# A change to a kernel

A Trainium2 kernel in Tile. Each change is traced through the code before it is run; then its result is given, and at the end why.

## The inputs

From the reference program:

~~~python
D_MODEL = 1024
BATCH = 1
SEQ = 512
DEPTH = 2
N_HEADS = 16
HEAD_DIM = D_MODEL // N_HEADS
HD = N_HEADS * HEAD_DIM
D_FF = ((8 * D_MODEL + 3 * 256 - 1) // (3 * 256)) * 256
PLE_DIM = 256
BLOCK_Q = 128
N_A = DEPTH // 2
N_B = DEPTH - N_A
EPS = 1e-6
kernel_name = 'yoco_stickbreak_fox_hybrid'
_drawn_inputs = setup_inputs
def setup_inputs(seed: int = 0) -> dict:
    key = jax.random.key(seed)
    ks = jax.random.split(key, 20)
    f32 = jnp.float32
    def w(k, shape, fan_in, extra=1.0):
        return jax.random.normal(k, shape, f32) * (fan_in ** -0.5) * extra
    def gain(k, shape):
        return 1.0 + 0.05 * jax.random.normal(k, shape, f32)
    res_scale = (2.0 * DEPTH) ** -0.5
    return {
        'x': jax.random.normal(ks[0], (BATCH, SEQ, D_MODEL), f32),
        'p': jax.random.normal(ks[1], (DEPTH, BATCH, SEQ, PLE_DIM), f32),
        'attn_norm_g': gain(ks[2], (DEPTH, D_MODEL)),
        'sb_w_qkv': w(ks[3], (N_A, D_MODEL, 3 * HD), D_MODEL),
        'sb_w_o': w(ks[4], (N_A, HD, D_MODEL), HD, res_scale),
        'shared_norm_g': gain(ks[5], (D_MODEL,)),
        'shared_w_kvf': w(ks[6], (D_MODEL, 2 * HD + N_HEADS), D_MODEL),
        'shared_b_f': 0.1 * jax.random.normal(ks[7], (N_HEADS,), f32),
        'shared_k_norm_g': gain(ks[8], (HEAD_DIM,)),
        'fox_w_q': w(ks[9], (N_B, D_MODEL, HD), D_MODEL),
        'fox_q_norm_g': gain(ks[10], (N_B, HEAD_DIM)),
        'fox_w_o': w(ks[11], (N_B, HD, D_MODEL), HD, res_scale),
        'ffn_norm_g': gain(ks[12], (DEPTH, D_MODEL)),
        'ffn_w_gu': w(ks[13], (DEPTH, D_MODEL, 2 * D_FF), D_MODEL),
        'ffn_w_d': w(ks[14], (DEPTH, D_FF, D_MODEL), D_FF, res_scale),
        'ple_norm_g': gain(ks[15], (DEPTH, D_MODEL)),
        'ple_w_gate': w(ks[16], (DEPTH, D_MODEL, D_MODEL), D_MODEL),
        'ple_w_proj': w(ks[17], (DEPTH, PLE_DIM, D_MODEL), PLE_DIM, res_scale),
    }
def setup_inputs(seed=0):
    import zlib
    import numpy as np
    out = dict(_drawn_inputs(seed))
    spreads = {}
    factors = {'attn_norm_g': 2.671,
     'shared_norm_g': 3.205,
     'shared_b_f': 5.806,
     'shared_k_norm_g': 8.0,
     'fox_q_norm_g': 6.839,
     'ple_norm_g': 8.0}
    for name, (base, spread) in spreads.items():
        noise = np.random.default_rng([zlib.crc32(name.encode()), seed]).standard_normal(out[name].shape)
        drawn = base * np.exp(spread * noise) if base else spread * noise
        out[name] = __import__('jax').numpy.asarray(drawn.astype(out[name].dtype))
    for name, factor in factors.items():
        out[name] = (out[name] * factor).astype(out[name].dtype)
    return out
~~~

## The kernel

This version passes the check below.

~~~python
from contextlib import ExitStack, nullcontext
import numpy as np
import concourse.bass as bass
import concourse.tile as tile
from concourse import mybir
from concourse.masks import make_identity
from concourse._compat import with_exitstack
F32 = mybir.dt.float32
F32R = mybir.dt.float32r
AF = mybir.ActivationFunctionType
ALU = mybir.AluOpType
PSUM = bass.MemoryType.PSUM
P = 128
S = 512
ND = 8
NF = 22
NH = 16
NP = 8
EPS = 1e-6
EXPLN = "natural_log_exp_and_others"
LASTS = [(0, 384), (384, 128)]
FULL = [(0, 512)]
G_ATTN = (0, 32)
G_FFN = (8, 40)
G_PLE = (16, 48)
G_SHARED = 24
C_KG, C_QG, C_BF = 56, 57, 58
NG = 60
WO_SPLIT = 4
I32 = mybir.dt.int32
BF16 = mybir.dt.bfloat16
def run(steps):
    while True:
        try:
            next(steps)
        except StopIteration as e:
            return e.value
class Filler:
    def __init__(self):
        self.queue = []
    def add(self, name, steps):
        self.queue.append((name, steps))
    def pump(self, n):
        while n > 0 and self.queue:
            try:
                next(self.queue[0][1])
                n -= 1
            except StopIteration:
                self.queue.pop(0)
                n -= 1
    def finish(self, name):
        while any(q[0] == name for q in self.queue):
            self.pump(1)
    def drain(self):
        while self.queue:
            self.pump(1)
@with_exitstack
def trunk(ctx, tc, xT, pT, small, wf, wall, out, dump=None):
    nc = tc.nc
    dump = dump or {}
    const = ctx.enter_context(tc.tile_pool(name="const", bufs=1))
    res = ctx.enter_context(tc.tile_pool(name="res", bufs=1))
    wpool = ctx.enter_context(tc.tile_pool(name="wpool", bufs=3))
    tp = ctx.enter_context(tc.tile_pool(name="tp", bufs=4))
    ppool = {}
    dpool = ctx.enter_context(tc.tile_pool(name="dpool", bufs=1, space=bass.MemoryType.DRAM))
    sm = const.tile([P, NG], F32, name="sm")
    nc.sync.dma_start(sm, small)
    h = []
    for k in range(ND):
        h.append(res.tile([P, S], F32, name=f"h{k}", tag=f"h{k}"))
    ident = const.tile([P, P], F32, name="ident")
    make_identity(nc, ident)
    identb = const.tile([P, P], BF16, name="identb")
    nc.vector.tensor_copy(identb, ident)
    masks = []
    for i, (op, fill) in enumerate(((ALU.is_gt, -1.0e30), (ALU.is_ge, 1.0e30))):
        mf = tp.tile([P, S], F32, name="mf", tag="ta")
        nc.gpsimd.memset(mf[:, :P], 0.0)
        nc.gpsimd.affine_select(out=mf[:, :P], in_=mf[:, :P], pattern=[[1, P]], compare_op=op,
                                fill=fill, base=0, channel_multiplier=-1)
        mb = const.tile([P, P], BF16, name=f"mask{i}")
        nc.vector.tensor_copy(mb, mf[:, :P])
        masks.append(mb)
    one = const.tile([P, 1], F32, name="one")
    nc.vector.memset(one, 1.0)
    gq8 = const.tile([P, 1], F32, name="gq8")
    nc.vector.tensor_scalar_mul(gq8, sm[:, C_QG:C_QG + 1], -0.125)
    def table(name):
        tc.keep_in_program_order(nc.scalar.preload_act_table_set(name))
    def minus(out, a, b):
        nc.vector.tensor_tensor(out, a, b.bitcast(F32), ALU.subtract)
    raws, units = {}, {}
    gains = {}
    state = {"unit": 0, "block": 0, "low": "vector"}
    NU = wall.shape[0]
    def fetch(u):
        raws[u] = wpool.tile([P, 1024], F32, name=f"raw{u}", tag="raw", bufs=2)
        nc.sync.dma_start(raws[u], wall[u])
    def load_unit(u):
        if u not in raws:
            fetch(u)
        raw = raws.pop(u)
        wh = wpool.tile([P, 1024], F32R, name=f"wh{u}", tag="wh", bufs=WBUFS)
        wl = wpool.tile([P, 1024], F32R, name=f"wl{u}", tag="wl", bufs=WBUFS)
        if u in gains:
            c0, nk = gains[u]
            n = 1024 // nk
            for k in range(nk):
                c, g = slice(k * n, (k + 1) * n), sm[:, c0 + k:c0 + k + 1]
                nc.scalar.activation(wh[:, c], raw[:, c], AF.Copy, scale=g)
                nc.vector.scalar_tensor_tensor(wl[:, c], raw[:, c], g, wh[:, c].bitcast(F32),
                                               ALU.mult, ALU.subtract)
        else:
            nc.scalar.copy(wh, raw)
            if state["low"] == "dma":
                nc.scalar.activation(wl, raw, AF.Copy, scale=-1.0)
                nc.gpsimd.dma_start(wl, wall[u], accum_op=ALU.add)
            else:
                minus(wl, raw, wh)
        units[u] = (wh, wl)
    def block(b, nb=1):
        u = b // 8
        while state["unit"] <= min(u + AHEAD, NU - 1):
            load_unit(state["unit"])
            state["unit"] += 1
        wh, wl = units[u]
        c = (b % 8) * P
        return wh[:, c:c + nb * P], wl[:, c:c + nb * P]
    def take(n):
        b = state["block"]
        state["block"] = b + n
        return b
    bh = [res.tile([P, ND, S], F32R, name=f"bh{i}", tag=f"bh{i}") for i in range(2)]
    bl = [res.tile([P, ND, S], F32R, name=f"bl{i}", tag=f"bl{i}") for i in range(2)]
    acc = res.tile([P, S], F32, name="acc")
    def emit_x(k, buf, gcol, square=True, c0=0, cn=S):
        c = slice(c0, c0 + cn)
        xh, xl, x = bh[buf][:, k, c], bl[buf][:, k, c], h[k][:, c]
        if gcol is None:
            nc.scalar.copy(xh, x)
            minus(xl, x, xh)
        else:
            g = sm[:, gcol + k:gcol + k + 1]
            nc.scalar.activation(xh, x, AF.Copy, scale=g)
            nc.vector.scalar_tensor_tensor(xl, x, g, xh.bitcast(F32), ALU.mult, ALU.subtract)
        if square:
            add_square(k, c0, cn)
    def add_square(k, c0=0, cn=S):
        c = slice(c0, c0 + cn)
        if k == 0:
            nc.scalar.activation(acc[:, c], h[k][:, c], AF.Square)
        else:
            sq = tp.tile([P, S], F32, name="sq", tag="ta")
            nc.scalar.activation(sq[:, :cn], h[k][:, c], AF.Square)
            nc.vector.tensor_tensor(acc[:, c], acc[:, c], sq[:, :cn], ALU.add)
    def newton(m, n, i):
        r = tp.tile([P, n], F32, name="r", tag=f"r{i}")
        u = tp.tile([P, n], F32, name="u", tag=f"u{i}")
        nc.vector.tensor_single_scalar(u.bitcast(I32), m.bitcast(I32), 1, op=ALU.arith_shift_right)
        nc.vector.tensor_scalar(r.bitcast(I32), u.bitcast(I32), -1.0, float(0x5F3759DF),
                                op0=ALU.mult, op1=ALU.add)
        for _ in range(3):
            nc.vector.tensor_tensor(u, r, r, ALU.mult)
            nc.vector.scalar_tensor_tensor(u, u, -0.5, m, ALU.mult, ALU.mult)
            nc.vector.scalar_tensor_tensor(r, u, 1.5, r, ALU.add, ALU.mult)
        return r
    def pin(mm, first):
        if first:
            tc.keep_in_program_order(mm)
    def norm_sums(pool=None, tag="d"):
        ps = (pool or ppool["d"]).tile([P, S], F32, name="ssq", tag=tag)
        for j in range(4):
            pin(nc.tensor.matmul(ps[:, j:j + 1], acc[:, j * P:(j + 1) * P], one, start=True, stop=True),
                j == 0)
        m = tp.tile([P, 4], F32, name="m", tag="m")
        nc.vector.tensor_scalar(m, ps[:, :4], 1.0 / 1024, EPS, op0=ALU.mult, op1=ALU.add)
        return m, newton(m, 4, 4)
    def norm_spread(r, pool, tag):
        pb = pool.tile([P, S], F32, name="pb", tag=tag)
        for j in range(4):
            pin(nc.tensor.matmul(pb[:, j * P:(j + 1) * P], r[:, j:j + 1].to_broadcast([P, P]), ident,
                                 start=True, stop=True), j == 0)
        rb = tp.tile([P, S], F32, name="rb", tag="rb", bufs=1)
        nc.scalar.copy(rb, pb)
        return rb
    def norm_bounce(r):
        row = dpool.tile([4, P], F32, name="row", tag="row", bufs=2)
        nc.sync.dma_start(row.rearrange("j p -> p j"), r)
        rb = tp.tile([P, S], F32, name="rb", tag="rb", bufs=1)
        nc.sync.dma_start(rb, row.rearrange("j p -> (j p)").unsqueeze(0).to_broadcast([P, S]))
        return rb
    def mm3(ps, wblk, xh, xl, first, last):
        wh, wl = wblk
        nc.tensor.matmul(ps, wh, xh, start=first, stop=False)
        nc.tensor.matmul(ps, wh, xl, start=False, stop=False)
        nc.tensor.matmul(ps, wl, xh, start=False, stop=last)
    def dense_steps(b0, xs, c0=0, cn=S):
        ps = ppool["d"].tile([P, S], F32, name="ps", tag="d")
        for i, (xh, xl) in enumerate(xs):
            mm3(ps[:, :cn], block(b0 + i), xh[:, c0:c0 + cn], xl[:, c0:c0 + cn],
                i == 0, i == len(xs) - 1)
            if i < len(xs) - 1:
                yield
        return ps
    def dense(*args):
        return run(dense_steps(*args))
    def operand(buf, ks=range(ND)):
        return [(bh[buf][:, k, :], bl[buf][:, k, :]) for k in ks]
    def grow(n, ps, c0=0, cn=S):
        nc.vector.tensor_tensor(h[n][:, c0:c0 + cn], h[n][:, c0:c0 + cn], ps[:, :cn], ALU.add)
    def ffn(layer, buf, g_next):
        last = layer == 1
        with tc.tile_pool(name=f"pf{layer}", bufs=8, space=PSUM, reuse_waits="tile") as ppool["d"], \
                tc.tile_pool(name=f"ffn{layer}", bufs=1, reuse_waits="tile") as fp, \
                tc.tile_pool(name=f"fft{layer}", bufs=2, reuse_waits="tile") as ft:
            NO = NF - ND
            eh = fp.tile([P, NO, S], F32R, name="eh")
            el = fp.tile([P, NO, S], F32R, name="el")
            acts = operand(1 - buf) + [(eh[:, f, :], el[:, f, :]) for f in range(NO)]
            xs = operand(buf)
            table("silu_and_others")
            rb = None
            waiting = []
            def gated():
                f, g, u = waiting.pop(0)
                s = ft.tile([P, S], F32, name="s", tag="s")
                nc.vector.tensor_tensor(s, g, rb, ALU.mult)
                nc.scalar.activation(s, s, AF.Silu)
                nc.vector.tensor_tensor(s, s, u, ALU.mult)
                nc.vector.tensor_tensor(s, s, rb, ALU.mult)
                ah, al = acts[f]
                nc.scalar.copy(ah, s)
                minus(al, s, ah)
            for f in range(NF):
                g = dense(take(8), xs)
                u = dense(take(8), xs)
                waiting.append((f, g, u))
                if f == 0:
                    m, r = norm_sums()
                elif f == 1:
                    rb = norm_bounce(r)
                    gated()
                    gated()
                else:
                    gated()
            table("sigmoid_and_others")
            pf = ft.tile([P, 2, S], F32, name="pf", tag="pf", bufs=1)
            ph = ft.tile([P, 2, S], F32R, name="ph", tag="ph", bufs=1)
            pl = ft.tile([P, 2, S], F32R, name="pl", tag="pl", bufs=1)
            nc.sync.dma_start(pf, pT[layer].rearrange("p (k s) -> p k s", k=2))
            nc.scalar.copy(ph, pf)
            minus(pl, pf, ph)
            for n in range(ND):
                grow(n, dense(take(NF), acts))
                emit_x(n, buf, G_PLE[layer])
            dumph(f"h_ffn{layer}")
            px = [(ph[:, k, :], pl[:, k, :]) for k in range(2)]
            tiles = [(n, 0, S) for n in range(ND)]
            tiles[-1:] = [(ND - 1, c0, cn) for c0, cn in LASTS]
            def gate():
                n, c0, cn, pp, pg = waiting.pop(0)
                s = ft.tile([P, S], F32, name="s", tag="s")
                nc.vector.tensor_tensor(s[:, :cn], pg[:, :cn], rb[:, c0:c0 + cn], ALU.mult)
                nc.scalar.activation(s[:, :cn], s[:, :cn], AF.Sigmoid)
                nc.vector.tensor_tensor(s[:, :cn], s[:, :cn], pp[:, :cn], ALU.mult)
                grow(n, s, c0, cn)
                if last:
                    nc.sync.dma_start(out[:, n * S + c0:n * S + c0 + cn], h[n][:, c0:c0 + cn])
                else:
                    emit_x(n, 1 - buf, g_next, True, c0, cn)
            blocks = [take(10) for n in range(ND)]
            for i, (n, c0, cn) in enumerate(tiles):
                if i == 0:
                    pp = dense(blocks[n], px, c0, cn)
                pg = dense(blocks[n] + 2, xs, c0, cn)
                if i > 0:
                    pp = dense(blocks[n], px, c0, cn)
                waiting.append((n, c0, cn, pp, pg))
                if i == 0:
                    m, r = norm_sums()
                elif i == 1:
                    rb = norm_bounce(r)
                    gate()
                    gate()
                else:
                    gate()
            dumph(f"h_ple{layer}")
    def dumph(name):
        if name in dump:
            for k in range(ND):
                nc.sync.dma_start(dump[name][:, k * S:(k + 1) * S], h[k])
    def attention(layer, buf):
        stick = layer == 0
        mask = masks[layer]
        xs = operand(buf)
        with tc.tile_pool(name=f"pa{layer}", bufs=1, space=PSUM, reuse_waits="tile") as pa, \
                tc.tile_pool(name=f"pz{layer}", bufs=ZB[layer], space=PSUM, reuse_waits="tile") as pz, \
                tc.tile_pool(name=f"pd{layer}", bufs=3, space=PSUM, reuse_waits="tile") as ppool["d"], \
                tc.tile_pool(name=f"at1{layer}", bufs=1, reuse_waits="tile") as a1, \
                tc.tile_pool(name=f"at2{layer}", bufs=2, reuse_waits="tile") as a2:
            w3h = a1.tile([P, 512], F32R, name="w3h")
            w3l = a1.tile([P, 512], F32R, name="w3l")
            w2h = a1.tile([P, 640], F32R, name="w2h")
            w2l = a1.tile([P, 640], F32R, name="w2l")
            w1h = a1.tile([P, 256], F32R, name="w1h")
            w1l = a1.tile([P, 256], F32R, name="w1l")
            nc.gpsimd.memset(w2h[:, 512:640].bitcast(F32), 0.0)
            nc.gpsimd.memset(w2l[:, 512:640].bitcast(F32), 0.0)
            vq = {}
            def by_token(xs, emit, halves=((0,), (1,))):
                b = take(16)
                for hs in halves:
                    pss = {t2: ppool["d"].tile([P, 2, 256], F32, name="psv", tag="d") for t2 in hs}
                    for k in range(ND):
                        wh, wl = block(b + 2 * k, 2)
                        for t2, ps in pss.items():
                            for st in range(2):
                                c = (t2 * 2 + st) * P
                                xh, xl = xs[k][0][:, c:c + P], xs[k][1][:, c:c + P]
                                first = k == 0 and st == 0
                                lastk = k == ND - 1 and st == 1
                                nc.tensor.matmul(ps[:, st], xh, wh, start=first, stop=False)
                                nc.tensor.matmul(ps[:, st], xh, wl, start=False, stop=False)
                                nc.tensor.matmul(ps[:, st], xl, wh, start=False, stop=lastk)
                        if k < ND - 1:
                            yield
                    for t2, ps in pss.items():
                        emit(t2 * 2, ps)
                    if hs[-1] == 0:
                        yield
            def value_tile(q):
                vq[q] = a2.tile([P, 4, 4, 2, 64], F32R, name="v", tag="v")
                return vq[q]
            def keep_values(v, r):
                def emit(t0, ps):
                    src = ps.rearrange("p s (a d) -> p s a d", a=4)
                    if r is None:
                        vh, vl = v[:, t0:t0 + 2, :, 0, :], v[:, t0:t0 + 2, :, 1, :]
                        nc.scalar.copy(vh, src)
                        minus(vl, src, vh)
                    else:
                        for st in range(2):
                            rc = r[:, t0 + st:t0 + st + 1]
                            vh, vl = v[:, t0 + st, :, 0, :], v[:, t0 + st, :, 1, :]
                            nc.scalar.activation(vh, src[:, st], AF.Copy, scale=rc)
                            nc.vector.scalar_tensor_tensor(vl, src[:, st], rc, vh.bitcast(F32),
                                                           ALU.mult, ALU.subtract)
                return emit
            def values(q, r):
                yield from by_token(xs, keep_values(value_tile(q), r))
            if stick:
                ys = operand(1 - buf)
                held = []
                run(by_token(ys, lambda t0, ps: held.append((t0, ps)), ((0, 1),)))
                m, r = norm_sums(pz, "z")
                keep = keep_values(value_tile(0), r)
                for t0, ps in held:
                    keep(t0, ps)
                v1 = by_token(ys, keep_values(value_tile(1), r))
                for _ in range(6):
                    next(v1)
                rb = norm_spread(r, pz, "z")
                run(v1)
                def normalise():
                    for k in range(ND):
                        y = tp.tile([P, S], F32, name="y", tag="ta")
                        nc.vector.scalar_tensor_tensor(
                            y, h[k], sm[:, G_ATTN[0] + k:G_ATTN[0] + k + 1], rb, ALU.mult, ALU.mult)
                        nc.scalar.copy(xs[k][0], y)
                        minus(xs[k][1], y, xs[k][0])
                        yield
                norm = normalise()
            oh, ol = bh[1 - buf], bl[1 - buf]
            if not stick:
                wfr = tp.tile([P, S], F32, name="wfr", tag="ta")
                nc.sync.dma_start(wfr[:, :P], wf)
                w3 = wfr[:, :P].rearrange("p (k n) -> p k n", k=8)
                nc.vector.tensor_tensor(
                    w3, w3, sm[:, G_SHARED:G_SHARED + 8].unsqueeze(2).to_broadcast([P, 8, 16]), ALU.mult)
                wfs = tp.tile([P, S], F32R, name="wfs", tag="ta")[:, :384].rearrange("p (k n) -> p k n", k=8)
                nc.gpsimd.memset(wfs.bitcast(F32), 0.0)
                nc.scalar.copy(wfs[:, :, :16], w3)
                minus(wfs[:, :, 32:48], w3, wfs[:, :, :16])
            def forget():
                fps = ppool["d"].tile([P, S], F32, name="fps", tag="d")
                for k in range(ND):
                    last = k == ND - 1
                    if not last:
                        nc.tensor.matmul(fps[:48], wfs[:, k, :], xs[k][0], start=k == 0, stop=False)
                    nc.tensor.matmul(fps[:16], wfs[:, k, :16], xs[k][1], start=False, stop=False)
                    if last:
                        nc.tensor.matmul(fps[:48], wfs[:, k, :], xs[k][0], start=False, stop=True)
                zf = tp.tile([P, S], F32, name="zf", tag="ta")
                nc.scalar.copy(zf[:16], fps[32:48])
                nc.vector.tensor_tensor(zf[:16], zf[:16], fps[:16], ALU.add)
                nc.vector.tensor_tensor(zf[:16], zf[:16], rb[:16], ALU.mult)
                nc.vector.tensor_scalar_add(zf[:16], zf[:16], sm[:16, C_BF:C_BF + 1])
                ef = tp.tile([P, S], F32, name="ef", tag="ta")
                nc.scalar.activation(ef[:16], zf[:16], AF.Abs)
                nc.scalar.activation(ef[:16], ef[:16], AF.Exp, scale=-1.0)
                nc.scalar.activation(ef[:16], ef[:16], AF.Ln, bias=1.0)
                nc.vector.scalar_tensor_tensor(zf[:16], zf[:16], 0.0, ef[:16], ALU.min, ALU.subtract)
                gex = tp.tile([P, S], F32, name="gex", tag="ta")[:16]
                nc.vector.tensor_tensor_scan(gex, zf[:16], zf[:16], 0.0, ALU.add, ALU.bypass)
                nc.vector.tensor_tensor(gex, zf[:16], gex, ALU.subtract)
                if "gex" in dump:
                    nc.sync.dma_start(dump["gex"], gex)
                gdram = dpool.tile([16, S], F32, name="gdram")
                nc.sync.dma_start(gdram, gex)
                return gdram
            dd = {}
            def put(p, qs, qsc, ks, ksc):
                qd = [a2.tile([P, S], F32R, name="qd", tag="qd", bufs=4) for _ in range(2)]
                kd = [a2.tile([P, S], F32R, name="kd", tag="kd", bufs=4) for _ in range(2)]
                ke = [a2.tile([P, S], F32R, name="ke", tag="ke", bufs=4) for _ in range(2)]
                mine = [slice(0, 64), slice(64, 128)]
                other = [slice(64, 128), slice(0, 64)]
                def sc(s, i):
                    return s if isinstance(s, float) else s[mine[i]]
                def split(hi, hp, lo, lp, x, scale):
                    for i in range(2):
                        nc.scalar.activation(hi[i][hp[i]], x[mine[i]], AF.Copy, scale=sc(scale, i))
                    for i in range(2):
                        nc.vector.scalar_tensor_tensor(lo[i][lp[i]], x[mine[i]], sc(scale, i),
                                                       hi[i][hp[i]].bitcast(F32), ALU.mult, ALU.subtract)
                def put_q(qs):
                    split(qd, mine, qd, other, qs, qsc)
                def put_k(ks):
                    split(ke, mine, kd, mine, ks, ksc)
                    for i in range(2):
                        for a, b in ((kd, ke), (ke, kd)):
                            nc.gpsimd.dma_start(a[i][other[i]].bitcast(F32), b[i][mine[i]].bitcast(F32))
                k = yield from ks
                put_k(k)
                yield
                q = yield from qs
                put_q(q)
                for i in range(2):
                    dd[2 * p + i] = (qd[i], kd[i], ke[i])
            def qk(p):
                kb, qb = take(8), take(8)
                yield from put(p, dense_steps(qb, xs), 0.125, dense_steps(kb, xs), 1.0)
            def raw_qk(p):
                kb, qb = take(8), take(8)
                def steps(b):
                    g = dense_steps(b, ys)
                    for i in range(ND):
                        try:
                            next(g)
                        except StopIteration as e:
                            ps = e.value
                        else:
                            if i % 4 == 2:
                                next(norm, None)
                            yield
                    t = tp.tile([P, S], F32, name="qk0", tag="ta")
                    nc.vector.tensor_tensor(t, ps, rb, ALU.mult)
                    next(norm, None)
                    return t
                yield from put(p, steps(qb), 0.125, steps(kb), 1.0)
                if p == RAW_PAIRS - 1:
                    run(norm)
            qn = {}
            tok = {"r": None}
            def group(g, before=None):
                for what in "qk":
                    t = a2.tile([P, 4, 256], F32, name="qn", tag="qn" + what, bufs=1)
                    qn[g, what] = t
                    def emit(t0, ps):
                        flat = ps.rearrange("p s (a d) -> p (s a) d", a=4)
                        sq = tp.tile([P, 8, 64], F32, name="sqn", tag="ta")
                        nc.scalar.activation(sq, flat, AF.Square)
                        mm = tp.tile([P, 8], F32, name="mm", tag="mm")
                        nc.vector.tensor_reduce(mm, sq, mybir.AxisListType.X, ALU.add)
                        m3 = mm.rearrange("p (s a) -> p s a", s=2)
                        nc.vector.scalar_tensor_tensor(
                            m3, m3, 1.0 / 64, tok["em"][:, t0:t0 + 2].unsqueeze(2).to_broadcast([P, 2, 4]),
                            ALU.mult, ALU.add)
                        r2 = tp.tile([P, 8], F32, name="r2", tag="r2")
                        u2 = tp.tile([P, 8], F32, name="u2", tag="u2")
                        nc.scalar.activation(r2, mm, AF.Ln)
                        nc.scalar.activation(r2, r2, AF.Exp, scale=-0.5)
                        nc.vector.tensor_tensor(u2, r2, r2, ALU.mult)
                        nc.vector.scalar_tensor_tensor(u2, u2, -0.5, mm, ALU.mult, ALU.mult)
                        nc.vector.scalar_tensor_tensor(r2, u2, 1.5, r2, ALU.add, ALU.mult)
                        nc.vector.tensor_tensor(
                            t[:, t0:t0 + 2].rearrange("p s (a d) -> p (s a) d", a=4), flat,
                            r2.unsqueeze(2).to_broadcast([P, 8, 64]), ALU.mult)
                    if what == "q" and before is not None:
                        held = []
                        yield from by_token(xs, lambda t0, ps: held.append((t0, ps)), ((0, 1),))
                        before()
                        for a in held:
                            emit(*a)
                    else:
                        yield from by_token(xs, emit)
                    if what == "q":
                        yield
            def expand(p):
                def turned(what):
                    def f():
                        ps = pz.tile([P, S], F32, name="qt", tag="n", bufs=1)
                        for st in range(4):
                            nc.tensor.transpose(ps[:, st * P:(st + 1) * P],
                                                qn[p // 2, what][:, st, (p % 2) * P:(p % 2 + 1) * P], ident)
                        return ps
                        yield
                    return f()
                yield from put(p, turned("q"), gq8, turned("k"), sm[:, C_KG:C_KG + 1])
            def scores(zt, c, n, d, j, s0):
                qd, kd, ke = d
                t = slice(j * P, (j + 1) * P)
                nc.tensor.matmul(zt[:, c:c + n], qd[:, t], ke[:, s0:s0 + n], start=True, stop=False)
                nc.tensor.matmul(zt[:, c:c + n], qd[:, t], kd[:, s0:s0 + n], start=False, stop=False)
                cm = c + j * P - s0
                nc.tensor.matmul(zt[:, cm:cm + P], identb, mask, start=False, stop=True)
            TILES = [[(0, 0, 512)], [(1, 0, 384)], [(2, 0, 256), (3, 256, 128)]]
            ww = {}
            def front(hd):
                d = dd.pop(hd)
                ws = {}
                if not stick:
                    gb = a2.tile([P, S], F32, name="gb", tag="gb")
                    nc.gpsimd.dma_start(gb, gdram[hd:hd + 1, :].to_broadcast([P, S]))
                for ti, segs in enumerate(TILES):
                    n = sum(sg[2] for sg in segs)
                    z = pz.tile([P, S], F32, name="z", tag="z")
                    if ti == 2:
                        scores(z, 128, 256, d, 3, 256)
                    scores(z, 0, segs[0][2], d, segs[0][0], segs[0][0] * P)
                    z = z[:, :n]
                    w = a2.tile([P, S], F32, name="w", tag="w", bufs=WB[layer])
                    if stick:
                        e = tp.tile([P, S], F32, name="e", tag="ta")
                        nc.scalar.activation(e[:, :n], z, AF.Sigmoid, scale=-1.0)
                        nc.scalar.activation(w[:, :n], z, AF.Sigmoid)
                        for j, c, m in segs:
                            nc.vector.tensor_tensor_scan(e[:, c:c + m], e[:, c:c + m], e[:, c:c + m], 1.0,
                                                         ALU.mult, ALU.bypass)
                            nc.vector.tensor_tensor(w[:, c + 1:c + m], w[:, c + 1:c + m],
                                                    e[:, c:c + m - 1], ALU.mult)
                    else:
                        mx = a2.tile([P, 4], F32, name="mx", tag="mx", bufs=4)
                        ns = len(segs)
                        for si, (j, c, m) in enumerate(segs):
                            nc.vector.tensor_tensor_reduce(
                                w[:, c:c + m], z[:, c:c + m], gb[:, j * P:], 1.0, 3.0e38,
                                ALU.add, ALU.min, mx[:, si:si + 1])
                        for si, (j, c, m) in enumerate(segs):
                            nc.scalar.activation(w[:, c:c + m], w[:, c:c + m], AF.Exp, scale=-1.0,
                                                 bias=mx[:, si:si + 1], accum_out=mx[:, 2 + si:3 + si])
                        nc.vector.reciprocal(mx[:, 2:2 + ns], mx[:, 2:2 + ns])
                        for si, (j, c, m) in enumerate(segs):
                            nc.scalar.activation(w[:, c:c + m], w[:, c:c + m], AF.Copy,
                                                 scale=mx[:, 2 + si:3 + si])
                    for j, c, m in segs:
                        ws[j] = (w, c)
                    if ti < 2:
                        yield
                ww[hd] = ws
            at = {}
            def back(hd):
                ws = ww.pop(hd)
                p, i = hd // 2, hd % 2
                if i == 0:
                    at[p] = a2.tile([P, S], F32, name="at", tag="at", bufs=1)
                po = pa.tile([P, S], F32, name="po", tag="v")
                v = vq[hd // 4]
                def blk(j, s):
                    w, c = ws[j]
                    return w[:, c + (s - j) * P:c + (s - j + 1) * P]
                groups = [
                    ([(j, 3) for j in range(4)], w3h, w3l, [(3, 0, 512)]),
                    ([(j, 2) for j in range(3)] + [(0, 0)], w2h, w2l, [(2, 0, 384), (0, 384, 256)]),
                    ([(0, 1), (1, 1)], w1h, w1l, [(1, 0, 256)]),
                ]
                def turn(gi):
                    blks, th, tl, uses = groups[gi]
                    n = len(blks) * P
                    pt = pa.tile([P, S], F32, name="pt", tag="t", bufs=TB[layer])
                    for bi, (j, s) in enumerate(blks):
                        nc.tensor.transpose(pt[:, bi * P:(bi + 1) * P], blk(j, s), ident)
                    nc.scalar.copy(th[:, :n], pt[:, :n])
                    minus(tl[:, :n], pt[:, :n], th[:, :n])
                def product(gi, low):
                    blks, th, tl, uses = groups[gi]
                    for s, c, m in uses:
                        vv = v[:, s, hd % 4].rearrange("p a d -> p (a d)")
                        nc.tensor.matmul(po[:, :m], vv, (tl if low else th)[:, c:c + m],
                                         start=gi == 0 and not low, stop=gi == 2 and low)
                turn(0)
                yield
                turn(1)
                yield
                product(0, False)
                yield
                turn(2)
                yield
                product(1, False)
                product(0, True)
                yield
                product(2, False)
                product(1, True)
                product(2, True)
                mine = slice(64 * i, 64 * i + 64)
                other = slice(64 - 64 * i, 128 - 64 * i)
                a = at[p]
                nc.scalar.copy(a[mine], po[other])
                nc.vector.tensor_tensor(a[mine], a[mine], po[mine], ALU.add)
                if i == 1:
                    nc.scalar.copy(oh[:, p, :], a)
                    minus(ol[:, p, :], a, oh[:, p, :])
            state["low"] = LOW[layer]
            fill = Filler()
            if stick:
                run(raw_qk(0))
            else:
                def sums():
                    m, tok["r"] = norm_sums()
                    tok["em"] = a1.tile([P, 4], F32, name="em")
                    nc.vector.tensor_scalar_mul(tok["em"], m, EPS)
                run(group(0, sums))
                rb = norm_bounce(tok["r"])
                run(expand(0))
                gdram = forget()
            for e in attn_order(layer)[3 if stick else 2:]:
                i = int(e[1:])
                fill.add(e, (raw_qk(i) if i < RAW_PAIRS else qk(i)) if e[0] == "p" else expand(i) if e[0] == "e" else
                         group(i) if e[0] == "g" else values(i, tok["r"]))
            def first_part():
                for n in range(ND):
                    ps = yield from dense_steps(take(WO_SPLIT), operand(1 - buf, range(WO_SPLIT)))
                    grow(n, ps)
                    yield
            run(front(0))
            with (tc.manual_schedule(engines={mybir.EngineType.PE}) if PIN[layer] else nullcontext()):
                for hd in range(NH):
                    if hd == 2 * WO_SPLIT:
                        fill.add("wo", first_part())
                    if hd + 1 < NH:
                        fill.finish(f"{'p' if stick else 'e'}{(hd + 1) // 2}")
                        f = front(hd + 1)
                    else:
                        f = iter(())
                    if hd % 4 == 0:
                        fill.finish(f"v{hd // 4}")
                    g = back(hd)
                    for what, n in STEPS[layer]:
                        next(f if what == "f" else g, None)
                        fill.pump(n)
                    run(g)
            fill.drain()
            state["low"] = "vector"
            if "o" in dump:
                nc.sync.dma_start(dump["o"].rearrange("p (k s) -> p k s", k=8), oh.bitcast(F32))
            late = operand(1 - buf, range(WO_SPLIT, NP))
            bs = [take(len(late)) for n in range(ND)]
            early = []
            for n in range(2):
                ps = ppool["d"].tile([P, S], F32, name="ps", tag="d")
                for i, (xh, xl) in enumerate(late[:-1]):
                    mm3(ps, block(bs[n] + i), xh, xl, i == 0, False)
                early.append(ps)
            for n in range(ND):
                if n < len(early):
                    ps = early[n]
                    mm3(ps, block(bs[n] + len(late) - 1), *late[-1], False, True)
                else:
                    ps = dense(bs[n], late)
                grow(n, ps)
                emit_x(n, buf, G_FFN[layer])
            dumph(f"h_att{layer}")
    for i, b in enumerate(unit_kinds(1)):
        if b is not None:
            gains[U_LAYER1 + i] = {"a0": (G_ATTN[1], 4), "a1": (G_ATTN[1] + 4, 4),
                                   "s0": (G_SHARED, 4), "s1": (G_SHARED + 4, 4)}[b]
    table("sigmoid_and_others")
    for k in range(ND):
        nc.sync.dma_start(h[k], xT[:, k * S:(k + 1) * S])
        if k in (0, 4):
            fetch(k // 4)
    for k in range(ND):
        emit_x(k, 1, G_ATTN[0], False)
        if k in (0, 4):
            load_unit(state["unit"])
            state["unit"] += 1
    for k in range(ND):
        add_square(k)
    attention(0, 0)
    ffn(0, 0, None)
    if "stop1" in dump:
        return
    table(EXPLN)
    attention(1, 1)
    ffn(1, 1, None)
AHEAD = 3
WBUFS = 4
LOW = ("vector", "vector")
ZB = (2, 1)
TB = (2, 2)
WB = (6, 4)
RAW_PAIRS = 2
PIN = (0, 0)
STEPS = [
    [("f", 1), ("f", 1), ("f", 2), ("g", 2), ("g", 1), ("g", 1), ("g", 1), ("g", 2), ("g", 1)],
    [("f", 1), ("f", 2), ("g", 2), ("f", 2), ("g", 1), ("g", 1), ("g", 1), ("g", 2), ("g", 2)],
]
def attn_order(layer):
    if layer == 0:
        return ["v0", "v1", "p0", "p1", "p2", "p3", "v2", "p4", "p5", "v3", "p6", "p7"]
    return ["g0", "e0", "v0", "e1", "g1", "e2", "v1", "e3", "g2", "e4", "v2", "e5", "g3", "e6", "v3", "e7"]
def unit_kinds(layer):
    r = []
    for e in attn_order(layer):
        r += {"v": ["s0", "s1"], "p": ["q", "k"], "g": ["a0", "a1", "s0", "s1"], "e": []}[e[0]]
    return r
U_ATT = 24 + 8
U_FFN = 44 + 22
U_PLE = 10
U_LAYER1 = U_ATT + U_FFN + U_PLE
def tiles(w):
    K, N = w.shape
    return w.reshape(K // P, P, N // P, P).transpose(0, 2, 1, 3)
def layout(i):
    f = {k: np.asarray(v) for k, v in i.items()}
    blocks = []
    def ntile(t, n):
        blocks.extend(t[k, n] for k in range(t.shape[0]))
    def attn(layer, wq, wk, wv, wo):
        tq, tk, tv, to = map(tiles, (wq, wk, wv, wo))
        for e in attn_order(layer):
            i = int(e[1:])
            for t in {"v": [tv], "g": [tq, tk]}.get(e[0], []):
                for k in range(ND):
                    blocks.extend((t[k, 2 * i], t[k, 2 * i + 1]))
            if e[0] == "p":
                ntile(tk, i)
                ntile(tq, i)
        for ks in (range(WO_SPLIT), range(WO_SPLIT, NP)):
            for n in range(ND):
                blocks.extend(to[k, n] for k in ks)
    for layer in range(2):
        if layer == 0:
            w = f["sb_w_qkv"][0]
            attn(0, w[:, :1024], w[:, 1024:2048], w[:, 2048:], f["sb_w_o"][0])
        else:
            w = f["shared_w_kvf"]
            attn(1, f["fox_w_q"][0], w[:, :1024], w[:, 1024:2048], f["fox_w_o"][0])
        tgu, td = tiles(f["ffn_w_gu"][layer]), tiles(f["ffn_w_d"][layer])
        for t in range(NF):
            ntile(tgu, t)
            ntile(tgu, NF + t)
        for n in range(ND):
            ntile(td, n)
        tg, tp = tiles(f["ple_w_gate"][layer]), tiles(f["ple_w_proj"][layer])
        for n in range(ND):
            ntile(tp, n)
            ntile(tg, n)
    wall = np.stack(blocks).reshape(-1, 8, P, P).transpose(0, 2, 1, 3).reshape(-1, P, 1024)
    def back(a, n):
        return a[::-1].T.reshape(n, P, S).transpose(1, 0, 2).reshape(P, n * S)
    def cols(g):
        return g.reshape(ND, P).T
    small = np.zeros((P, NG), np.float32)
    for l in range(2):
        for nm, c in (("attn_norm_g", G_ATTN), ("ffn_norm_g", G_FFN), ("ple_norm_g", G_PLE)):
            small[:, c[l]:c[l] + ND] = cols(f[nm][l])
    small[:, G_SHARED:G_SHARED + ND] = cols(f["shared_norm_g"])
    small[:, C_KG] = np.tile(f["shared_k_norm_g"], 2)
    small[:, C_QG] = np.tile(f["fox_q_norm_g"][0], 2)
    small[:NH, C_BF] = f["shared_b_f"]
    wfl = f["shared_w_kvf"][:, 2048:].reshape(ND, P, NH).transpose(1, 0, 2).reshape(P, ND * NH)
    c = np.ascontiguousarray
    return {
        "in_x_dram": c(back(f["x"][0], ND)),
        "in_p_dram": c(np.stack([back(f["p"][l, 0], 2) for l in range(2)])),
        "in_small_dram": small,
        "in_wf_dram": c(wfl),
        "in_w_dram": c(wall),
    }
def kernel(**inputs):
    import concourse.bacc as _bacc
    from concourse.bass_utils import run_bass_kernel_spmd as _run
    nc = _bacc.Bacc("TRN2", target_bir_lowering=False, num_devices=1)
    arrays = layout(inputs)
    args = [nc.dram_tensor(n, a.shape, mybir.dt.from_np(a.dtype), kind="ExternalInput").ap()
            for n, a in arrays.items()]
    o = nc.dram_tensor("out_0_dram", (P, ND * S), F32, kind="ExternalOutput").ap()
    with tile.TileContext(nc) as tc:
        trunk(tc, *args, o)
    r = _run(nc, [arrays], core_ids=[0])
    got = r.results[0]["out_0_dram"]
    return np.ascontiguousarray(
        got.reshape(P, ND, S).transpose(2, 1, 0).reshape(S, ND * P)[::-1])[None]
~~~

## The check

Each version is built for the chip and then run in the instruction-level simulator with its race detector on. The run must end, and the outputs must be finite and agree with the reference within bounds. A version can fail by a data race, a semaphore race, a deadlock, NaN or inf, wrong values, a read of memory that it has not written, or a refusal by the build. The simulator fills memory that was never written with NaN and refuses most reads of bytes that still belong to an earlier tile. Tile gives a tile its slot at its first write; tiles of one tag take their slots in the order in which the code first writes them, while other ready work may be reordered; a deadlock over slots is found when the kernel is built. The race detector takes semaphore waits and drains, with what follows from them, as order. Queue order serves between TensorE's matmuls and transposes, except in the row-tile case below; on another engine it does not order a compute instruction's write after an earlier compute instruction's read, whatever the distance. It also counts as data races, when nothing orders them, two engines on one PSUM bank and 32-partition quadrant, reads included; two matmuls from different row tiles of one tiling mode into one bank and quadrant; and two Pool instructions in which different Q7 cores both read or both write the same 16 partitions, the cores being counted from each operand's start partition. A wait on an engine's compute instruction covers its earlier compute instructions. Most reads of SBUF or PSUM bytes last written under another tensor's name are refused, padding included.

## Change 1, to the kernel above

~~~diff
--- before.py
+++ after.py
@@ -308,6 +308,7 @@
             nc.gpsimd.memset(w2h[:, 512:640].bitcast(F32), 0.0)
             nc.gpsimd.memset(w2l[:, 512:640].bitcast(F32), 0.0)
             vq = {}
+            tok = {}
             def by_token(xs, emit, halves=((0,), (1,))):
                 b = take(16)
                 for hs in halves:
@@ -335,42 +336,31 @@
             def keep_values(v, r):
                 def emit(t0, ps):
                     src = ps.rearrange("p s (a d) -> p s a d", a=4)
-                    if r is None:
-                        vh, vl = v[:, t0:t0 + 2, :, 0, :], v[:, t0:t0 + 2, :, 1, :]
-                        nc.scalar.copy(vh, src)
-                        minus(vl, src, vh)
-                    else:
-                        for st in range(2):
-                            rc = r[:, t0 + st:t0 + st + 1]
-                            vh, vl = v[:, t0 + st, :, 0, :], v[:, t0 + st, :, 1, :]
-                            nc.scalar.activation(vh, src[:, st], AF.Copy, scale=rc)
-                            nc.vector.scalar_tensor_tensor(vl, src[:, st], rc, vh.bitcast(F32),
-                                                           ALU.mult, ALU.subtract)
+                    for st in range(2):
+                        rc = r[:, t0 + st:t0 + st + 1]
+                        vh, vl = v[:, t0 + st, :, 0, :], v[:, t0 + st, :, 1, :]
+                        nc.scalar.activation(vh, src[:, st], AF.Copy, scale=rc)
+                        nc.vector.scalar_tensor_tensor(vl, src[:, st], rc, vh.bitcast(F32),
+                                                       ALU.mult, ALU.subtract)
                 return emit
             def values(q, r):
                 yield from by_token(xs, keep_values(value_tile(q), r))
             if stick:
-                ys = operand(1 - buf)
                 held = []
-                run(by_token(ys, lambda t0, ps: held.append((t0, ps)), ((0, 1),)))
+                run(by_token(xs, lambda t0, ps: held.append((t0, ps)), ((0, 1),)))
                 m, r = norm_sums(pz, "z")
+                tok["r"] = r
+                for sign in (1, -1):
+                    tok[sign] = a1.tile([P, 4], F32, name="rq")
+                    nc.vector.tensor_scalar_mul(tok[sign], r, sign * 0.125)
                 keep = keep_values(value_tile(0), r)
                 for t0, ps in held:
                     keep(t0, ps)
-                v1 = by_token(ys, keep_values(value_tile(1), r))
+                v1 = by_token(xs, keep_values(value_tile(1), r))
                 for _ in range(6):
                     next(v1)
                 rb = norm_spread(r, pz, "z")
                 run(v1)
-                def normalise():
-                    for k in range(ND):
-                        y = tp.tile([P, S], F32, name="y", tag="ta")
-                        nc.vector.scalar_tensor_tensor(
-                            y, h[k], sm[:, G_ATTN[0] + k:G_ATTN[0] + k + 1], rb, ALU.mult, ALU.mult)
-                        nc.scalar.copy(xs[k][0], y)
-                        minus(xs[k][1], y, xs[k][0])
-                        yield
-                norm = normalise()
             oh, ol = bh[1 - buf], bl[1 - buf]
             if not stick:
                 wfr = tp.tile([P, S], F32, name="wfr", tag="ta")
@@ -394,7 +384,7 @@
                 zf = tp.tile([P, S], F32, name="zf", tag="ta")
                 nc.scalar.copy(zf[:16], fps[32:48])
                 nc.vector.tensor_tensor(zf[:16], zf[:16], fps[:16], ALU.add)
-                nc.vector.tensor_tensor(zf[:16], zf[:16], rb[:16], ALU.mult)
+                nc.vector.tensor_tensor(zf[:16], zf[:16], tok["rb"][:16], ALU.mult)
                 nc.vector.tensor_scalar_add(zf[:16], zf[:16], sm[:16, C_BF:C_BF + 1])
                 ef = tp.tile([P, S], F32, name="ef", tag="ta")
                 nc.scalar.activation(ef[:16], zf[:16], AF.Abs)
@@ -407,7 +397,7 @@
                 if "gex" in dump:
                     nc.sync.dma_start(dump["gex"], gex)
                 gdram = dpool.tile([16, S], F32, name="gdram")
-                nc.sync.dma_start(gdram, gex)
+                nc.gpsimd.dma_start(gdram, gex)
                 return gdram
             dd = {}
             def put(p, qs, qsc, ks, ksc):
@@ -440,29 +430,13 @@
                     dd[2 * p + i] = (qd[i], kd[i], ke[i])
             def qk(p):
                 kb, qb = take(8), take(8)
-                yield from put(p, dense_steps(qb, xs), 0.125, dense_steps(kb, xs), 1.0)
-            def raw_qk(p):
-                kb, qb = take(8), take(8)
-                def steps(b):
-                    g = dense_steps(b, ys)
-                    for i in range(ND):
-                        try:
-                            next(g)
-                        except StopIteration as e:
-                            ps = e.value
-                        else:
-                            if i % 4 == 2:
-                                next(norm, None)
-                            yield
-                    t = tp.tile([P, S], F32, name="qk0", tag="ta")
+                def keys():
+                    ps = yield from dense_steps(kb, xs)
+                    t = tp.tile([P, S], F32, name="kr", tag="ta")
                     nc.vector.tensor_tensor(t, ps, rb, ALU.mult)
-                    next(norm, None)
                     return t
-                yield from put(p, steps(qb), 0.125, steps(kb), 1.0)
-                if p == RAW_PAIRS - 1:
-                    run(norm)
+                yield from put(p, dense_steps(qb, xs), 1.0, keys(), 1.0)
             qn = {}
-            tok = {"r": None}
             def group(g, before=None):
                 for what in "qk":
                     t = a2.tile([P, 4, 256], F32, name="qn", tag="qn" + what, bufs=1)
@@ -533,8 +507,10 @@
                     w = a2.tile([P, S], F32, name="w", tag="w", bufs=WB[layer])
                     if stick:
                         e = tp.tile([P, S], F32, name="e", tag="ta")
-                        nc.scalar.activation(e[:, :n], z, AF.Sigmoid, scale=-1.0)
-                        nc.scalar.activation(w[:, :n], z, AF.Sigmoid)
+                        for out, sign in ((e, -1), (w, 1)):
+                            for j, c, m in segs:
+                                nc.scalar.activation(out[:, c:c + m], z[:, c:c + m], AF.Sigmoid,
+                                                     scale=tok[sign][:, j:j + 1])
                         for j, c, m in segs:
                             nc.vector.tensor_tensor_scan(e[:, c:c + m], e[:, c:c + m], e[:, c:c + m], 1.0,
                                                          ALU.mult, ALU.bypass)
@@ -614,19 +590,20 @@
             state["low"] = LOW[layer]
             fill = Filler()
             if stick:
-                run(raw_qk(0))
+                run(qk(0))
             else:
                 def sums():
-                    m, tok["r"] = norm_sums()
+                    m, tok["r"] = norm_sums(pz, "z")
                     tok["em"] = a1.tile([P, 4], F32, name="em")
                     nc.vector.tensor_scalar_mul(tok["em"], m, EPS)
+                    tok["rb"] = norm_bounce(tok["r"])
+                    tok["g"] = forget()
                 run(group(0, sums))
-                rb = norm_bounce(tok["r"])
+                gdram = tok["g"]
                 run(expand(0))
-                gdram = forget()
             for e in attn_order(layer)[3 if stick else 2:]:
                 i = int(e[1:])
-                fill.add(e, (raw_qk(i) if i < RAW_PAIRS else qk(i)) if e[0] == "p" else expand(i) if e[0] == "e" else
+                fill.add(e, qk(i) if e[0] == "p" else expand(i) if e[0] == "e" else
                          group(i) if e[0] == "g" else values(i, tok["r"]))
             def first_part():
                 for n in range(ND):
@@ -657,7 +634,7 @@
             late = operand(1 - buf, range(WO_SPLIT, NP))
             bs = [take(len(late)) for n in range(ND)]
             early = []
-            for n in range(2):
+            for n in range(3):
                 ps = ppool["d"].tile([P, S], F32, name="ps", tag="d")
                 for i, (xh, xl) in enumerate(late[:-1]):
                     mm3(ps, block(bs[n] + i), xh, xl, i == 0, False)
@@ -681,7 +658,7 @@
         if k in (0, 4):
             fetch(k // 4)
     for k in range(ND):
-        emit_x(k, 1, G_ATTN[0], False)
+        emit_x(k, 0, G_ATTN[0], False)
         if k in (0, 4):
             load_unit(state["unit"])
             state["unit"] += 1
@@ -700,7 +677,6 @@
 ZB = (2, 1)
 TB = (2, 2)
 WB = (6, 4)
-RAW_PAIRS = 2
 PIN = (0, 0)
 STEPS = [
     [("f", 1), ("f", 1), ("f", 2), ("g", 2), ("g", 1), ("g", 1), ("g", 1), ("g", 2), ("g", 1)],
~~~

### Trace

1. Hunks in order.
 - `tok = {}` moves up.
 - `keep_values` loses its `r is None` branch.
 - The stick prologue reads `xs`. It sets `tok["r"]` and makes two `[P, 4]` tiles named `rq` from `a1`. `normalise` is gone.
 - `forget` reads `tok["rb"]` and writes `gdram` from the Pool queue.
 - `qk` scales keys by `rb` into a `kr` tile (tag `ta`); `raw_qk` is gone.
 - `front` uses per-segment Sigmoids with `scale=tok[sign][:, j:j + 1]`.
 - `sums` takes its PSUM from `pz`, tag `z`, and runs `norm_bounce` and `forget`.
 - `early` has three `d` tiles.
 - The first `emit_x` writes buffer 0.

2. Buffers. Layer 0 is `attention(0, 0)`, so `xs = operand(0)`, and `emit_x(k, 0, G_ATTN[0], False)` writes `bh[0]` and `bl[0]` for k = 0..7. `oh, ol = bh[1], bl[1]` are written by `back` and read only afterwards by `first_part` and `late`. Nothing reads `ys` any more. The final `emit_x(n, buf, ...)` rewrites `bh[0]` after the last projections, and Tile tracks that write after read. This closes.

3. Arithmetic of layer 0. `norm_sums` puts token j*128+p at partition p, column j. Query block j has its tokens on the partitions of `z`, so scale column j is the right reciprocal norm, with 0.125 folded in. Keys are multiplied by `rb`, whose column s carries token s. For tile 2, `segs` is `(2,0,256),(3,256,128)`, so columns 0..255 use column 2 and columns 256..383 use column 3. The mask's -1e30 times a positive scale stays finite, and Sigmoid gives 0 or 1. Values take `tok["r"]` for q = 2 and 3, where the old code gave None after normalisation. The values are consistent.

4. `for out, sign in ...` inside `front` binds a name local to `front`. `ffn` still sees trunk's `out` as the DRAM output. This closes.

5. Do the two `rq` tiles both have room? The lines are:
 `for sign in (1, -1):`
 `tok[sign] = a1.tile([P, 4], F32, name="rq")`
 `nc.vector.tensor_scalar_mul(tok[sign], r, sign * 0.125)`
 The pool is `tc.tile_pool(name=f"at1{layer}", bufs=1, ...)`. No `tag` or `bufs` is given, and both trips run the same statement with the same name. The default tag comes from the name, and loop tiles share it, so both tiles fall under one tag with one slot. Elsewhere, tiles meant to live together get distinct names (`mask{i}`, `h{k}`) or an explicit larger `bufs` (`qd`, bufs=4).

6. Following the slot. Trip one: `tok[1]` gets the only `rq` slot at its multiply. Trip two: the multiply that first writes `tok[-1]` must wait until `tok[1]` is released. The release depends on every accessor of `tok[1]`, meaning the `w` Sigmoids of all heads: `front(0)` to `front(15)`, four per head, 64 reads.

7. Can those 64 reads finish without `tok[-1]`? In `front(0)`, ti = 0, the `z` tile takes slot 0 of tag `z` (ZB[0] = 2). The `e` Sigmoid reads `z` with `tok[-1]`, which is unwritten, so it waits. At ti = 1, `z` takes slot 1 and its `e` Sigmoid waits too. At ti = 2, the third `z` needs a slot, but both earlier `z` tiles still have a pending reader, the `e` Sigmoid. Its `w` Sigmoid, an accessor of `tok[1]`, therefore never becomes ready.

8. The cycle: write of `tok[-1]` waits on release of `tok[1]`; that waits on the `w` Sigmoid of head 0 tile 2; that waits on a `z` slot; that waits on the `e` Sigmoid of tile 0; that waits on the write of `tok[-1]`. Reordering ready work does not help, since every edge is a data or slot edge. The norm tiles that used `z` earlier (`ssq`, `pb`) are released by their own readers and add nothing.

9. Layer 1 `sums`. During the q group of `group(0, sums)`, two `psv` tiles are held from `d`, which has 3 slots. `forget` takes the third for `fps`, and `norm_sums` now uses `z`, one slot, free at that time. So `sums` and `forget` fit. In `ta` (4 slots) the order is `wfr`, `wfs`, `zf`, `ef`, `gex`; `gex` takes `wfr`'s slot after the split has read it. `tok["rb"]` is written by the bounce before `forget` reads it. `gdram = tok["g"]` is bound before any `front`.

10. `gdram` written from the Pool queue and read from the Pool queue: the Trainium skill's DMA page says one queue does not order dependent DMAs, and a completion wait is needed. Tile tracks `gdram` as a tile and emits that wait. This closes.

11. `early` with three `d` tiles: all three slots fill, then n = 0 finishes `early[0]` and `grow` reads it, freeing a slot well before n = 3 calls `dense`. `first_part` was drained before. No stall. In `qk`, `kr` is one more `ta` tile, read by `put_k` and soon free. The scale operand is a `[P, 1]` fp32 SBUF slice, which ScalarE accepts as a pointer operand.

12. Weighing. The buffer swap, scale algebra, layer 1 reshuffle and third early tile hold. The `rq` pair shares one slot while both must live through all heads, and the cycle of step 8 exists on every schedule. It would be met while the kernel is built, before any value is compared. The remaining doubt is only whether a default tag could differ between the two trips, which identical names make unlikely. The forecast is a slot deadlock.

Verdict before the run: it deadlocks (chance of passing: 5 in 100).

### Result

The version deadlocked.

~~~text
DeadlockException: Deadlock detected!
Tile rq_329 (needed by I-330, InstTensorScalarPtr from kernel.py::355) is waiting for a slot of tag 'rq' (without tag= or offset=, a tile's tag is its name) of pool 'at10' (bufs=1); all of that tag's slots are held by rq_327.
Tile z_568 (needed by I-569, InstMatmult from kernel.py::488) is waiting for a slot of tag 'z' (without tag= or offset=, a tile's tag is its name) of pool 'pz0' (bufs=2); all of that tag's slots are held by z_548, z_558.
Tile ps_938 (needed by I-945, InstMatmult from kernel.py::195) is waiting for a slot of tag 'd' of pool 'pd0' (bufs=3); all of that tag's slots are held by ps_601, ps_751, ps_840.
Tile qd_745 (needed by I-919, InstActivation from kernel.py::413) is waiting for a slot of tag 'qd' (without tag= or offset=, a tile's tag is its name) of pool 'at20' (bufs=4); all of that tag's slots are held by qd_466, qd_467, qd_595, qd_596.
Tile wh14_1014 (needed by I-1016, InstTensorCopy from kernel.py::115) is waiting for a slot of tag 'wh' of pool 'wpool' (bufs=4); all of that tag's slots are held by wh10_694, wh11_754, wh12_843, wh13_941.
Tile raw16_1147 (needed by I-1148, InstDMACopy from kernel.py::99) is waiting for a slot of tag 'raw' of pool 'wpool' (bufs=2); all of that tag's slots are held by raw14_1012, raw15_1096.
If the tiles on a line above must be live at the same time, raise bufs= for their tag or give some of them another tag.
  line 766, in kernel: with tile.TileContext(nc) as tc:
~~~

## Trying a fix

Steps 5 to 8 found this fault: `rq_329` is `tok[-1]`, waiting at line 355 for the one `rq` slot, held by `rq_327`, which is `tok[1]`. `z_568` is head 0's third score tile, behind `z_548` and `z_558`. A repair can supply two live `rq` slots.

~~~diff
--- before.py
+++ after.py
@@ -352,5 +352,5 @@
                 tok["r"] = r
                 for sign in (1, -1):
-                    tok[sign] = a1.tile([P, 4], F32, name="rq")
+                    tok[sign] = a1.tile([P, 4], F32, name="rq", bufs=2)
                     nc.vector.tensor_scalar_mul(tok[sign], r, sign * 0.125)
                 keep = keep_values(value_tile(0), r)
~~~

With two slots, both multiplies can write before any head, so the `e` Sigmoids run and `z` frees. The extra slot holds four fp32 values per partition. A hidden risk is the third `early` tile: its blocks request a weight unit four ahead, whose `wh` slot waits for the last use of the first unit. That use does not need the new unit, so no cycle follows. The scaling algebra holds. Chance of passing: 88 in 100.

The patched version passed the check.

The run confirms that two `rq` slots remove the deadlock and that no further fault fails the check; the patched version was not run on a chip. The patch cures the fault: both scale tiles stay live together, with no order added and nothing of the change given up. It costs one more small slot in `a1`. The third `early` tile passed along with the rest, but no run tested that hunk alone.

## Why change 1 failed

Tiles made without `tag=` or `offset=` take their name as tag; the message states this rule. Tiles of one tag share that tag's slots in their pool, here one. A slot is released after the last use of its tile, so tiles that must live together need a slot each. Before the change no such pair existed: the `e` Sigmoid took the constant `scale=-1.0`, and the `w` Sigmoid took no scale at all.

On a chip. The build stops while the instructions are being ordered, so no program exists and nothing reaches a chip.

The trace in hindsight. The forecast of a slot deadlock was right, by the real cause. Steps 5 to 8 decided it and hold: the message shows the same two waits, for the `rq` slot and for the third `z` slot.

Step 3 speaks only of a positive scale at the mask, which is true of `tok[1]` alone. `tok[-1]` is negative, and its product with -1e30 is finite too, so the `e` Sigmoid gives 1 there.

The doubt left in step 12, whether a default tag could differ between the two trips, is settled by the message: the tag is the tile's name.

The patched version passed as a whole. That agrees with steps 9 to 11 on the layer 1 `sums` order, the `gdram` write and read on the Pool queue, and the three `early` tiles, though none of these was tested alone.

To carry over. When a change makes more tiles under one tag than the tag has slots, whether the tag is given or comes from the name, find the earlier tiles that can hold the tag's slots when each later one is first written. Check whether each of those earlier tiles has a use that depends on the later tile, directly or through a wait for another slot. If so, no slot comes free for the later tile, and more slots for the tag or different tags for the tiles can cure it.
